# A change to a kernel

A Trainium2 kernel in Tile. Each change is traced through the code before it is run; then its result is given, and at the end why.

## The inputs

From the reference program:

~~~python
D_MODEL = 2048
BATCH = 1
SEQ = 256
DEPTH = 2
HEAD_DIM = 128
MIX_WIDTH = D_MODEL
A_HEADS = 4
A_NOPE = 128
A_ROPE = 64
A_V = 128
Q_LORA_RANK = 448
KV_LORA_RANK = 512
B_HEADS = 6
B_KV_HEADS = 2
B_GROUP = B_HEADS // B_KV_HEADS
GRID_W = 64
C_HEADS = 6
C_BRANCHES = ((128, 1), (512, 4), (2048, 16))
D_FF = 4 * D_MODEL
ROPE_THETA = 10000.0
Q_BLOCK = 128
EPS = 1e-6
NEG_INF = -1e30
IN_SIZES = (Q_LORA_RANK, KV_LORA_RANK, A_ROPE,
            B_HEADS * HEAD_DIM, B_KV_HEADS * HEAD_DIM, B_KV_HEADS * HEAD_DIM,
            C_HEADS * HEAD_DIM, C_HEADS * HEAD_DIM, C_HEADS * HEAD_DIM)
IN_WIDTH = sum(IN_SIZES)
OUT_SIZES = (A_HEADS * A_V, B_HEADS * HEAD_DIM, C_HEADS * HEAD_DIM)
kernel_name = "hymba_style_mla_gqa2d_dilated_encoder"
_drawn_inputs = setup_inputs
def setup_inputs(seed: int = 0) -> dict:
    key = jax.random.key(seed)
    ks = jax.random.split(key, 16)
    f32 = jnp.float32
    def nrm(k, shape, scale):
        return jax.random.normal(k, shape, f32) * scale
    def gain(k, shape):
        return 1.0 + 0.02 * jax.random.normal(k, shape, f32)
    return {
        "x": jax.random.normal(ks[0], (BATCH, SEQ, D_MODEL), f32),
        "ln1_g": gain(ks[1], (DEPTH, D_MODEL)),
        "w_in": nrm(ks[2], (DEPTH, D_MODEL, IN_WIDTH), D_MODEL ** -0.5),
        "g_q_a": gain(ks[3], (DEPTH, Q_LORA_RANK)),
        "w_uq": nrm(ks[4], (DEPTH, Q_LORA_RANK, A_HEADS * (A_NOPE + A_ROPE)), Q_LORA_RANK ** -0.5),
        "g_kv_a": gain(ks[5], (DEPTH, KV_LORA_RANK)),
        "w_ukv": nrm(ks[6], (DEPTH, KV_LORA_RANK, A_HEADS * (A_NOPE + A_V)), KV_LORA_RANK ** -0.5),
        "g_qn_b": gain(ks[7], (DEPTH, HEAD_DIM)),
        "g_kn_b": gain(ks[8], (DEPTH, HEAD_DIM)),
        "g_out": gain(ks[9], (DEPTH, MIX_WIDTH)),
        "w_out": nrm(ks[10], (DEPTH, MIX_WIDTH, D_MODEL), MIX_WIDTH ** -0.5),
        "ln2_g": gain(ks[11], (DEPTH, D_MODEL)),
        "w_ff1": nrm(ks[12], (DEPTH, D_MODEL, D_FF), D_MODEL ** -0.5),
        "w_ff2": nrm(ks[13], (DEPTH, D_FF, D_MODEL), D_FF ** -0.5),
        "ln_f_g": gain(ks[14], (D_MODEL,)),
    }
def setup_inputs(seed=0):
    import zlib
    import numpy as np
    out = dict(_drawn_inputs(seed))
    spreads = {}
    factors = {'g_q_a': 8.0,
     'g_kv_a': 4.593,
     'g_qn_b': 6.376,
     'g_kn_b': 6.73,
     'g_out': 2.99,
     'ln2_g': 3.117,
     'ln_f_g': 2.822}
    for name, (base, spread) in spreads.items():
        noise = np.random.default_rng([zlib.crc32(name.encode()), seed]).standard_normal(out[name].shape)
        drawn = base * np.exp(spread * noise) if base else spread * noise
        out[name] = __import__('jax').numpy.asarray(drawn.astype(out[name].dtype))
    for name, factor in factors.items():
        out[name] = (out[name] * factor).astype(out[name].dtype)
    return out
~~~

## The kernel

This version passes the check below. Parts that the changes do not touch are left out, as marked.

~~~python
import math
from collections import defaultdict
from contextlib import ExitStack
import concourse.bass as bass
import concourse.tile as tile
from concourse import mybir
from concourse.masks import make_identity
from concourse._compat import with_exitstack
F32 = mybir.dt.float32
F32R = mybir.dt.float32r
AF = mybir.ActivationFunctionType
ALU = mybir.AluOpType
AX = mybir.AxisListType
PSUM = bass.MemoryType.PSUM
P = 128
T = 256
D = 2048
KT = 16
DEPTH = 2
EPS = 1e-6
NG = 58
HL_BUFS = 5
RAW_BUFS = 3
WARM = 12
def split_chunks(u, n):
    if u == 0:
        return [512, 512, 1024]
    return [n] if n <= 1024 else [n // 2, n // 2]
GROUP = {"s": 0, "a": 0, "b": 0, "u": 1, "v": 0, "c": 0, "o": 2, "p": 2, "w": 2, "f": 3, "g": 4}
NGROUP = 5
def layer_units():
    names = [f"s{c}" for c in range(4)] + [f"a{m}" for m in range(4, 8)]
    names += ["b0", "b1", "un", "b2", "b3", "ur", "b4", "b5", "uk", "b6", "b7", "uv"]
    names += [f"v{k}" for k in range(8)]
    names += [f"c{m}" for m in range(12)]
# ... lines 36 to 38 left out
    for q in range(4):
        names += [f"f{16 * q + m}" for m in range(16)]
        names += [f"g{16 * q + m}" for m in range(16)]
    cols = {"ur": 1024, "o": 1024, "w": 1024}
    return [(n, cols.get(n, cols.get(n[0], 2048))) for n in names]
UNITS = layer_units()
POS = {n: i for i, (n, _) in enumerate(UNITS)}
# ... lines 46 to 56 left out
):
    nc = tc.nc
    pe, act, dve, pool, sp = nc.tensor, nc.scalar, nc.vector, nc.gpsimd, nc.sync
    ctx.enter_context(tc.manual_schedule())
    const = ctx.enter_context(tc.tile_pool(name="const", bufs=1))
    sb = ctx.enter_context(tc.tile_pool(name="sb", bufs=1))
    ps = ctx.enter_context(tc.tile_pool(name="ps", bufs=1, space=PSUM))
    uid = [0]
    def nm(s):
        uid[0] += 1
        return f"{s}_{uid[0]}"
    def ring(dt=F32):
        return sb.tile([P, 512], dt, tag="ring", name=nm("ring"), bufs=26)
    def hxt():
        return sb.tile([P, 512], F32R, tag="hx", name=nm("hx"), bufs=16)
    def t1k():
        return sb.tile([P, T], F32, tag="t", name=nm("t"), bufs=6)
    def z2():
        return sb.tile([P, 512], F32, tag="z2", name=nm("z2"), bufs=4)
    def stat(n):
        return sb.tile([P, n], F32, tag=f"st{n}", name=nm("st"), bufs=8)
    def accbank():
        return ps.tile([P, 512], F32, tag="acc", name=nm("acc"), bufs=4)
    def attbank():
        return ps.tile([P, 512], F32, tag="att", name=nm("att"), bufs=3)
# ... lines 82 to 100 left out
    def load_part(u, c0, c1):
        g, o, n = unit_src[u]
        if c0 == 0:
            raw_t[u] = sb.tile([P, 2048], F32, tag="raw", name=nm("raw"), bufs=RAW_BUFS)
        src = ws[g][o:o + P * n].rearrange("(p n) -> p n", n=n)
        sp.dma_start(out=raw_t[u][:, c0:c1], in_=src[:, c0:c1])
    def load_to(u):
        while loaded[0] < min(u, len(units)):
            load_part(loaded[0], 0, unit_src[loaded[0]][2])
            loaded[0] += 1
    def split_to(c):
        while splitted[0] < min(c, len(chunks)):
# ... lines 113 to 116 left out
            hi = sb.tile([P, 1024], F32R, tag="hi", name=nm("hi"), bufs=HL_BUFS)
            lo = sb.tile([P, 1024], F32R, tag="lo", name=nm("lo"), bufs=HL_BUFS)
# ... lines 119 to 124 left out
    ones = const.tile([P, P], F32, name="ones")
    pool.memset(ones, 1.0)
    small = ps.tile([P, 512], F32, name="small")
    for _ in range(WARM):
        pe.matmul(small[:, :P], ones, ones, start=True, stop=True)
    g_sb = const.tile([P, 2 * NG], F32, name="g_sb")
    act.dma_start(out=g_sb, in_=gains)
    warm = const.tile([P, 1], F32, name="warm")
    act.activation(out=warm, in_=ones[:, 0:1], func=AF.Exp)
    xt = [const.tile([P, D], F32, name=f"xt{tb}") for tb in range(2)]
# ... lines 135 to 137 left out
    for g in range(8):
        sp.dma_start(out=xf[g], in_=xfeat[g])
        if g == 0:
            load_part(*parts.pop(0))
# ... lines 142 to 144 left out
    ones_r = const.tile([P, P], F32R, name="ones_r")
    pool.tensor_copy(out=ones_r, in_=ones)
    ident = const.tile([P, P], F32, name="ident")
    make_identity(nc, ident)
    nhalf = const.tile([P, 16], F32, name="nhalf")
    pool.memset(nhalf, -0.5)
    def xc(tb, c):
        return xt[tb][:, c * 512:(c + 1) * 512]
    def gcol(l, base, k):
        c = l * NG + base + k
        return g_sb[:, c:c + 1]
    G_LN1, G_LN2, G_OUT, G_QA, G_KVA, G_QN, G_KN = 0, 16, 32, 48, 52, 56, 57
    def scaled_split(dst, src, g):
        act.activation(out=dst[:, :T], in_=src, func=AF.Copy, scale=g)
        dve.scalar_tensor_tensor(out=dst[:, T:], in0=src, scalar=g, in1=dst[:, :T].bitcast(F32),
                                 op0=ALU.mult, op1=ALU.subtract)
    def new_acc():
        return sb.tile([P, T], F32, tag="sacc", name=nm("sacc"), bufs=3)
    def add_sq(acc, src, first, n=P):
        if first:
            pool.tensor_tensor(out=acc[:n], in0=src, in1=src, op=ALU.mult)
            return
        s = sb.tile([P, 512], F32, tag="sq", name=nm("sq"), bufs=2)
        pool.tensor_tensor(out=s[:n, :T], in0=src, in1=src, op=ALU.mult)
        pool.tensor_tensor(out=acc[:n], in0=acc[:n], in1=s[:n, :T], op=ALU.add)
    nsum = [0]
    def sums_tile():
        nsum[0] += 1
        c = 16 * (nsum[0] % 8)
        return small[:, c:c + 16]
    def token_sums(b, col, src):
        for tb in range(2):
            pe.matmul(b[:, col + tb:col + tb + 1], src[:, tb * P:(tb + 1) * P], ones[:, 0:1],
                      start=True, stop=True)
    def rsqrt_mean(sums, n, w):
        ms = stat(w)
        r = stat(w)
        dve.tensor_scalar(out=ms, in0=sums, scalar1=1.0 / n, scalar2=EPS, op0=ALU.mult, op1=ALU.add)
        pool.tensor_tensor(out=r, in0=ms, in1=nhalf[:, :w], op=ALU.pow)
        return r
    def bcast_diag(r):
        d = sb.tile([P, 512], F32R, tag="sq", name=nm("diag"), bufs=2)
# ... lines 187 to 192 left out
        return d
    def bcast_mm(d, b=None):
        if b is None:
            b = small[:, T:]
        pe.matmul(b, ones_r, d[:, :T], start=True, stop=False)
        pe.matmul(b, ones_r, d[:, T:], start=False, stop=True)
        return b
    def bcast_copy(b):
        t = rb_tile()
        act.activation(out=t, in_=b, func=AF.Copy)
        return t
    def rb_tile():
        return sb.tile([P, T], F32, tag="rb", name=nm("rb"), bufs=2)
    def zevac(acc, dst):
        t = t1k()
        act.activation(out=t, in_=acc[:, T:], func=AF.Copy)
        dve.tensor_tensor(out=dst, in0=acc[:, :T], in1=t, op=ALU.add)
    def square_sum(dst, tb, c):
        s = sb.tile([P, 512], F32, tag="sq", name=nm("sq"), bufs=2)
        act.activation(out=s, in_=xc(tb, c), func=AF.Square, accum_out=dst[:, 4 * tb + c:4 * tb + c + 1])
    def total(ss):
        t = stat(2)
        dve.tensor_reduce(out=t, in_=ss.rearrange("p (t c) -> p t c", c=4), axis=AX.X, op=ALU.add)
        return t
    def x_transposes(c):
        banks = [attbank() for _ in range(2)]
        for k in range(4):
            for tb in range(2):
                pe.transpose(banks[k // 2][:, (k % 2) * T + tb * P:(k % 2) * T + (tb + 1) * P],
                             xt[tb][:, (4 * c + k) * P:(4 * c + k + 1) * P], ident)
        return banks
    def x_operands(c, banks, nst, gbase, nl):
        for k in range(4):
            d = hxt()
            scaled_split(d, banks[k // 2][:, (k % 2) * T:(k % 2 + 1) * T], gcol(nl, gbase, 4 * c + k))
            nst["hx"].append(d)
# ... lines 229 to 233 left out
    def wtile(i, t, w=P):
        o = t * w
        for c in unit_chunks[i]:
            n = chunks[c][2]
            if o < n:
                return hi_t[c][:, o:o + w], lo_t[c][:, o:o + w]
            o -= n
    def mm_tile(i, t0, srcs, acc):
        n = len(srcs)
        for k in range(n):
            h, lo = wtile(i, t0 + k)
            s = srcs[k]
            pe.matmul(acc, h, s, start=k == 0, stop=False)
            pe.matmul(acc[:, T:], lo, s[:, :T], start=False, stop=k == n - 1)
    def layer(l):
        base = l * per_layer
        st = layer_state[l]
        def at(name, pos, f, d=0):
            i = POS[name] if isinstance(name, str) else name
            sched[base + i + d, pos].append(f)
        def define(name, f, e):
            slot_pe[base + POS[name]], slot_ev[base + POS[name]] = f, e
        hx = st["hx"]
        def load_tables():
            st["ta"] = ring()
            act.dma_start(out=st["ta"], in_=tabs[0])
            st["tb"] = ring()
            act.dma_start(out=st["tb"], in_=tabs[1])
        def gain_tables():
            for k, gi in (("tbq", G_QN), ("tbk", G_KN)):
                t = ring()
                dve.tensor_scalar(out=t, in0=st["tb"], scalar1=gcol(l, gi, 0), scalar2=None, op0=ALU.mult)
                st[k] = t
        def rope32(z, tab):
            zc = z.rearrange("p (a t) -> p a t", t=T)
            t2 = z2()
            c = tab[:, 0:T].unsqueeze(1).to_broadcast([P, 2, T])
            s_ = tab[:, T:2 * T].unsqueeze(1).to_broadcast([P, 2, T])
            v2 = t2.rearrange("p (a t) -> p a t", t=T)
            for eng, d, s in ((dve, 96, 64), (pool, 0, 32), (pool, 32, 0), (pool, 64, 96)):
                eng.tensor_tensor(out=v2[d:d + 32], in0=zc[s:s + 32], in1=s_[s:s + 32], op=ALU.mult)
            pool.tensor_tensor(out=zc, in0=zc, in1=c, op=ALU.mult)
            return z, t2
        def rope_add(t1, t2):
            dve.tensor_tensor(out=t1, in0=t1, in1=t2, op=ALU.add)
            return t1
        def split_tile(z, eng):
            hi, lo = ring(F32R), ring(F32R)
            act.activation(out=hi, in_=z, func=AF.Copy)
            eng.tensor_tensor(out=lo, in0=z, in1=hi.bitcast(F32), op=ALU.subtract)
            return hi, lo
        def gemm_acc(name, t0, srcs, acc=None):
            if acc is None:
                acc = accbank()
            mm_tile(base + POS[name], t0, srcs, acc)
            return acc
        at("s1", "post", load_tables)
        at("s3", "post", gain_tables)
        def a_ev(m, acc):
            st["z", m] = t1k()
            zevac(acc, st["z", m])
        def a_hi(m):
            z = st["z", m]
            d = ring(F32R)
            st.setdefault("cq" if m < 4 else "ckv", []).append(d)
            g = gcol(l, G_QA, m) if m < 4 else gcol(l, G_KVA, m - 4)
            act.activation(out=d[:, :T], in_=z, func=AF.Copy, scale=g)
        def a_lo(m):
            z = st["z", m]
            d = st["cq"][m] if m < 4 else st["ckv"][m - 4]
            g = gcol(l, G_QA, m) if m < 4 else gcol(l, G_KVA, m - 4)
            dve.scalar_tensor_tensor(out=d[:, T:], in0=z, scalar=g, in1=d[:, :T].bitcast(F32),
                                     op0=ALU.mult, op1=ALU.subtract)
            if m == 3:
                st["kr"] = sb.tile([P, T], F32, tag="kr", name=nm("kr"), bufs=1)
# ... lines 309 to 321 left out
            def f():
                if c == 0:
                    st["accs"] = [accbank() for _ in range(4)]
                for k in range(4):
                    s = hx[4 * c + k]
                    for m in range(4):
                        h, lo = wtile(base + POS[f"s{c}"], 4 * k + m)
                        a = st["accs"][m]
                        pe.matmul(a, h, s, start=c + k == 0, stop=False)
                        pe.matmul(a[:, T:], lo, s[:, :T], start=False, stop=c + k == 6)
            def e():
                if c == 3:
                    for m in range(4):
                        a_ev(m, st["accs"][m])
            define(f"s{c}", f, e)
        def mk_a(m):
            def f():
                st["acc"] = gemm_acc(f"a{m}", 0, hx, attbank() if m < 6 else None)
            define(f"a{m}", f, lambda: a_ev(m, st["acc"]))
# ... lines 341 to 343 left out
        def sums(key, *srcs):
            def f():
                b = st["sum_" + key] = sums_tile()
                for i, s in enumerate(srcs):
                    token_sums(b, 2 * i, s())
            return f
        def diag(key):
            def f():
                st["diag"] = bcast_diag(st[key])
            return f
        def bmm():
            st["bc"] = bcast_mm(st["diag"])
        def bcp(key):
            def f():
                st[key] = bcast_copy(st["bc"])
            return f
        def r1_fin():
            r1 = st["r1"] = rsqrt_mean(total(st["ssx"]), D, 2)
            st["r1sq"], st["r1h"] = stat(2), stat(2)
            dve.tensor_tensor(out=st["r1sq"], in0=r1, in1=r1, op=ALU.mult)
            dve.tensor_scalar(out=st["r1h"], in0=r1, scalar1=1.0 / math.sqrt(128), scalar2=None, op0=ALU.mult)
        at("a7", "pre", r1_fin)
        at("b0", "pre", diag("r1"))
        at("b0", "ext", bmm)
        at("b1", "pre", bcp("r1b"))
        def kpe():
            z, ta = st["kr"], st["ta"]
            k = ring(F32R)
            t1, t2 = t1k(), t1k()
            pool.tensor_tensor(out=t1[64:128], in0=z[64:128], in1=ta[64:128, 0:T], op=ALU.mult)
            dve.tensor_tensor(out=t2[64:96], in0=z[96:128], in1=ta[96:128, T:], op=ALU.mult)
            dve.tensor_tensor(out=t2[96:128], in0=z[64:96], in1=ta[64:96, T:], op=ALU.mult)
            dve.tensor_tensor(out=t1[64:128], in0=t1[64:128], in1=t2[64:128], op=ALU.add)
            dve.tensor_tensor(out=t1[64:128], in0=t1[64:128], in1=st["r1b"][64:128], op=ALU.mult)
            dve.tensor_copy(out=t1[0:64], in_=t1[64:128])
            act.activation(out=k[:, :T], in_=t1, func=AF.Copy)
            dve.tensor_tensor(out=k[:, T:], in0=t1, in1=k[:, :T].bitcast(F32), op=ALU.subtract)
            st["kpe"] = k
        at("b1", "post", kpe)
        def rq_fin():
            b = st["sum_q"]
# ... lines 385 to 387 left out
            dve.scalar_tensor_tensor(out=t[:, 2:4], in0=b[:, 2:4], scalar=1.0 / 512, in1=st["r1sq"],
                                     op0=ALU.mult, op1=ALU.mult)
            dve.tensor_scalar(out=t, in0=t, scalar1=EPS, scalar2=None, op0=ALU.add)
            pool.tensor_tensor(out=r, in0=t, in1=nhalf[:, :4], op=ALU.pow)
            st["rq_r"] = r
        def rq_fin2():
            r = st["rq_r"]
            st["rqh"], st["rkv"] = stat(2), stat(2)
            dve.scalar_tensor_tensor(out=st["rqh"], in0=r[:, 0:2], scalar=1.0 / math.sqrt(192), in1=st["r1"],
                                     op0=ALU.mult, op1=ALU.mult)
            dve.tensor_tensor(out=st["rkv"], in0=r[:, 2:4], in1=st["r1"], op=ALU.mult)
        at("b0", "ext", sums("q", lambda: st["accq"], lambda: st["acckv"]))
        at("b1", "pre", rq_fin)
        at("b1", "post", rq_fin2)
        at("un", "pre", diag("rkv"))
        at("un", "ext", bmm)
        at("b2", "pre", bcp("rkvb"))
        def mk_b(m):
            def f():
                st["acc"] = gemm_acc(f"b{m}", 0, hx)
            def e():
                if m == 0:
                    st["bq"] = []
                    st["ssb"] = stat(16)
                if m % 2 == 0:
                    st["zb"] = z2()
                zevac(st["acc"], st["zb"][:, (m % 2) * T:(m % 2 + 1) * T])
            define(f"b{m}", f, e)
        for m in range(8):
            mk_b(m)
        def b_sq():
            s = st["sqb"] = sb.tile([P, 512], F32, tag="sq", name=nm("sq"), bufs=2)
            act.activation(out=s, in_=st["zb"], func=AF.Square)
        def b_rope(p):
            st["br", p] = rope32(st["zb"], st["tbq"] if p < 3 else st["tbk"])
        def b_rope2(p):
            z = rope_add(*st["br", p])
            if p < 3:
                st["bq"].append(split_tile(z, pool))
            else:
                st["zk"] = z
        def b_sum_copy(p):
            dve.tensor_copy(out=st["ssb"][:, 4 * p:4 * p + 4], in_=st["sum_b"][:, 0:4])
        for p, name in enumerate(("un", "ur", "uk", "uv")):
            at(name, "pre", b_sq)
            at(name, "mid", lambda p=p: b_rope(p))
            at(name, "pre", lambda p=p: b_rope2(p), 2)
            at(name, "ext", sums("b", lambda: st["sqb"], lambda: st["sqb"][:, T:]))
            at(name, "pre", lambda p=p: b_sum_copy(p), 1)
        def rb_fin():
            ssv = st["ssb"].rearrange("p (h t) -> p h t", t=2)
            t, r = stat(16), stat(16)
            tv = t.rearrange("p (h t) -> p h t", t=2)
            r1sq = st["r1sq"].unsqueeze(1).to_broadcast([P, 8, 2])
            dve.scalar_tensor_tensor(out=tv, in0=ssv, scalar=1.0 / 128, in1=r1sq, op0=ALU.mult, op1=ALU.mult)
            dve.tensor_scalar(out=t, in0=t, scalar1=EPS, scalar2=None, op0=ALU.add)
            pool.tensor_tensor(out=r, in0=t, in1=nhalf[:, :16], op=ALU.pow)
            st["rb_r"] = r
        def rb_fin2():
            rv = st["rb_r"].rearrange("p (h t) -> p h t", t=2)
            r1 = st["r1"].unsqueeze(1)
            rs = st["rbh"] = stat(16)
            rsv = rs.rearrange("p (h t) -> p h t", t=2)
            dve.scalar_tensor_tensor(out=rsv[:, 0:6], in0=rv[:, 0:6], scalar=1.0 / math.sqrt(128),
                                     in1=r1.to_broadcast([P, 6, 2]), op0=ALU.mult, op1=ALU.mult)
            dve.tensor_tensor(out=rsv[:, 6:8], in0=rv[:, 6:8], in1=r1.to_broadcast([P, 2, 2]), op=ALU.mult)
            st["rk0"], st["rk1"] = rs[:, 12:14], rs[:, 14:16]
        def kb_diag():
            st["kd"] = [bcast_diag(st["rk0"]), bcast_diag(st["rk1"])]
        def kb_mm():
            b = st["kb"] = accbank()
            for j in range(2):
                bcast_mm(st["kd"][j], b[:, j * T:(j + 1) * T])
        def kb_scale():
            dve.tensor_tensor(out=st["zk"], in0=st["kb"], in1=st["zk"], op=ALU.mult)
            st["bq"].append(split_tile(st["zk"], dve))
        at("v0", "pre", rb_fin)
        at("v1", "pre", rb_fin2)
        at("v1", "mid", kb_diag)
        at("v1", "ext", kb_mm)
        at("v2", "pre", kb_scale)
        def un_pe():
            st["accs"] = [gemm_acc("un", 4 * h, st["cq"], attbank() if h < 2 else None) for h in range(4)]
        def un_ev(j):
            d = st["zq", j] = sb.tile([P, 512], F32, tag="pp", name=nm("zq"), bufs=5)
            for k in range(2):
                zevac(st["accs"][2 * j + k], d[:, k * T:(k + 1) * T])
        def un_split(j):
            st.setdefault("qn", []).append(split_tile(st["zq", j], pool))
        def ur_pe():
            st["accs"] = [gemm_acc("ur", 4 * j, st["cq"]) for j in range(2)]
        def ur_ev():
            st["zr"] = z2()
            for k in range(2):
                zevac(st["accs"][k], st["zr"][:, k * T:(k + 1) * T])
        def ur_rope():
            st["qrr"] = rope32(st["zr"], st["ta"])
        def ur_rope2():
            st["qr"] = split_tile(rope_add(*st["qrr"]), dve)
        def uk_pe():
            st["accs"] = [gemm_acc("uk", 4 * h, st["ckv"], attbank() if h < 2 else None) for h in range(4)]
        def uk_ev(j):
            d = st["zq", j] = sb.tile([P, 512], F32, tag="pp", name=nm("zq"), bufs=5)
            for k in range(2):
                s = d[:, k * T:(k + 1) * T]
                zevac(st["accs"][2 * j + k], s)
                pool.tensor_tensor(out=s, in0=s, in1=st["rkvb"], op=ALU.mult)
        def uk_split(j):
            st.setdefault("kn", []).append(split_tile(st["zq", j], pool))
        def v_mm(name, srcs, k0, kt, accs=None, n=4):
            for k in range(n):
                h, lo = wtile(base + POS[name], k, 512)
                s = srcs[k0 + k]
                first, last = k0 + k == 0, k0 + k == kt - 1
                for tb in range(2):
                    a = (accs or st["accv"])[tb]
                    sh = s[:, tb * P:(tb + 1) * P]
                    sl = s[:, T + tb * P:T + (tb + 1) * P]
                    pe.matmul(a, sh, h, start=first, stop=False)
                    pe.matmul(a, sh, lo, start=False, stop=False)
                    pe.matmul(a, sl, h, start=False, stop=last)
        def v_ev(scale):
            vs = [(ring(F32R), ring(F32R)) for _ in range(2)]
            for tb in range(2):
                act.activation(out=vs[tb][0], in_=st["accv"][tb], func=AF.Copy, scale=scale[:, tb:tb + 1])
            for tb in range(2):
                dve.scalar_tensor_tensor(out=vs[tb][1], in0=st["accv"][tb], scalar=scale[:, tb:tb + 1],
                                         in1=vs[tb][0].bitcast(F32), op0=ALU.mult, op1=ALU.subtract)
            return vs
        def uv_pe():
            st["accv"] = [accbank(), accbank()]
            v_mm("uv", st["ckv"], 0, 4)
        def uv_ev():
            st["va"] = v_ev(st["rkv"])
        define("un", un_pe, lambda: un_ev(1))
        at("un", "post", lambda: un_ev(0))
        for j in range(2):
            at("b2", "mid", lambda j=j: un_split(j))
            at("b6", "mid", lambda j=j: uk_split(j))
        define("ur", ur_pe, ur_ev)
        define("uk", uk_pe, lambda: uk_ev(1))
        at("uk", "post", lambda: uk_ev(0))
        define("uv", uv_pe, uv_ev)
        at("b5", "mid", ur_rope)
        at("b6", "pre", ur_rope2)
        def mk_v(k):
            def f():
                if k % 4 == 0:
                    st["accv"] = [accbank(), accbank()]
                v_mm(f"v{k}", hx, (k % 4) * 4, 16)
            def e():
                if k % 4 == 3:
                    st.setdefault("v", []).append(v_ev(st["r1"]))
            define(f"v{k}", f, e)
        for k in range(8):
            mk_v(k)
        def c_tables():
            src = ring()
            act.dma_start(out=src, in_=tabs[2])
            st["tc"] = src
            st["mask"] = ring()
            act.dma_start(out=st["mask"], in_=tabs[3])
        def c_tables2():
            st["cc"], st["sc"] = ring(), ring()
            for t, o in ((st["cc"], 0), (st["sc"], T)):
                src = st["tc"][:, o:o + T]
                dve.tensor_copy(out=t[:, :T], in_=src)
                dve.tensor_tensor(out=t[:, T:], in0=src, in1=st["r1b"], op=ALU.mult)
        at("uv", "post", c_tables)
        at("v2", "post", c_tables2)
        def mk_c(m):
            def f():
                st["acc"] = gemm_acc(f"c{m}", 0, hx)
            def e():
                if m == 0:
                    st["cqk"] = []
                if m % 2 == 0:
                    st["zc"] = z2()
                zevac(st["acc"], st["zc"][:, (m % 2) * T:(m % 2 + 1) * T])
            define(f"c{m}", f, e)
        def c_rope(h):
            z = st["zc"]
            t2 = z2()
            for eng, d, s in ((dve if h == 5 else pool, 0, 64), (pool, 64, 0)):
                eng.tensor_tensor(out=t2[d:d + 64], in0=z[s:s + 64], in1=st["sc"][s:s + 64], op=ALU.mult)
            pool.tensor_tensor(out=z, in0=z, in1=st["cc"], op=ALU.mult)
            st["crr"] = z, t2
        def c_rope2():
            st["crr"] = rope_add(*st["crr"])
        def c_rope3():
            st["cqk"].append(split_tile(st["crr"], pool))
        for m in range(12):
            mk_c(m)
        for h in range(6):
            at(POS["c0"] + 2 * h + 2, "pre" if h == 5 else "mid", lambda h=h: c_rope(h))
            at(POS["c0"] + 2 * h + 2, "post", c_rope2)
            at(POS["c0"] + 2 * h + 3, "pre", c_rope3)
        def mm3(o, a, b, asl, bsl, start, stop):
            pe.matmul(o, a[0][asl], b[0][bsl], start=start, stop=False)
            pe.matmul(o, a[0][asl], b[1][bsl], start=False, stop=False)
            pe.matmul(o, a[1][asl], b[0][bsl], start=False, stop=stop)
        def s_mm(g, h, hs):
            b = hs["s"] = attbank()
            every = slice(None)
            for tb in range(2):
                o = b[:, tb * T:(tb + 1) * T]
                def cols(c0, n=P):
                    return slice(c0, c0 + n)
                if g == "A":
                    c0 = (h % 2) * T
                    r = slice((h % 2) * 64, (h % 2) * 64 + 64)
                    kp = st["kpe"]
                    mm3(o, st["qn"][h // 2], st["kn"][h // 2], (every, cols(c0 + tb * P)), (every, cols(c0, T)),
                        True, False)
                    mm3(o, st["qr"], (kp[:, :T], kp[:, T:]), (r, cols((h // 2) * T + tb * P)), (r, cols(0, T)),
                        False, True)
                elif g == "B":
                    mm3(o, st["bq"][h // 2], st["bq"][3], (every, cols((h % 2) * T + tb * P)),
                        (every, cols((h // 3) * T, T)), True, True)
                else:
                    mm3(o, st["cqk"][h], st["cqk"][h], (every, cols(tb * P)), (every, cols(T, T)), True, True)
        def s_max(g, h, hs):
            p = hs["p"] = sb.tile([P, 512], F32, tag="pp", name=nm("p"), bufs=5)
# ... lines 611 to 626 left out
        def s_exp(hs):
            den = hs["den"] = stat(2)
            sc = hs["sc"]
            for tb in range(2):
                act.activation(out=hs["p"][:, tb * T:(tb + 1) * T], in_=hs["src"][:, tb * T:(tb + 1) * T],
                               func=AF.Exp, bias=hs["nb"][:, tb:tb + 1],
                               scale=1.0 if sc is None else sc[:, tb:tb + 1], accum_out=den[:, tb:tb + 1])
        def s_norm(hs):
            rec = stat(2)
            dve.reciprocal(out=rec, in_=hs["den"])
            for tb in range(2):
                o = hs["p"][:, tb * T:(tb + 1) * T]
                dve.tensor_scalar(out=o, in0=o, scalar1=rec[:, tb:tb + 1], scalar2=None, op0=ALU.mult)
        def transp(hs):
            b = hs["tb"] = attbank()
            p = hs["p"]
            for kb in range(2):
                for tb in range(2):
                    pe.transpose(b[:, kb * T + tb * P:kb * T + (tb + 1) * P],
                                 p[:, tb * T + kb * P:tb * T + (kb + 1) * P], ident)
        def t_copy(hs):
            hi, lo = hs["pt"] = [sb.tile([P, 512], F32R, tag="pp", name=nm("pt"), bufs=5) for _ in range(2)]
            act.activation(out=hi, in_=hs["tb"], func=AF.Copy)
            dve.tensor_tensor(out=lo, in0=hs["tb"], in1=hi.bitcast(F32), op=ALU.subtract)
        def pv_mm(g, h, hs):
            b = hs["pv"] = attbank()
            every = slice(None)
            for kb in range(2):
                if g == "A":
                    v, c = st["va"][kb], h
                elif g == "B":
                    v, c = st["v"][0][kb], h // 3
                else:
                    v, c = st["v"][(2 + h) // 4][kb], (2 + h) % 4
                mm3(b[:, :T], v, hs["pt"], (every, slice(c * P, (c + 1) * P)), (every, slice(kb * T, (kb + 1) * T)),
                    kb == 0, kb == 1)
        def o_ev(g, h, hs):
            o = sb.tile([P, T], F32, tag="o", name=nm("o"), bufs=6)
            act.activation(out=o, in_=hs["pv"][:, :T], func=AF.Copy)
            if h == 0:
                st["o" + g] = []
                st["acc" + g] = new_acc()
            add_sq(st["acc" + g], o, h == 0)
            st["o" + g].append(o)
        heads = [("A", h, POS["b7"] + h) for h in range(4)]
        heads += [("B", h, POS["v2"] + h) for h in range(6)]
        heads += [("C", h, POS["c3"] + 2 * h) for h in range(6)]
        for (g, h, s) in heads:
            hs = {}
            at(s + 3, "ext", lambda g=g, h=h, hs=hs: pv_mm(g, h, hs))
            at(s + 2, "ext", lambda hs=hs: transp(hs))
            at(s, "ext", lambda g=g, h=h, hs=hs: s_mm(g, h, hs))
            at(s + 4, "pre", lambda g=g, h=h, hs=hs: o_ev(g, h, hs))
            at(s + 3, "pre", lambda hs=hs: t_copy(hs))
            at(s + 1, "pre", lambda g=g, h=h, hs=hs: s_max(g, h, hs))
            at(s + 1, "mid", lambda hs=hs: s_exp(hs))
            at(s + 1, "mid", lambda hs=hs: s_norm(hs))
        def grp_fin(g, n):
            st["r" + g] = rsqrt_mean(st["sum_" + g][:, 0:2], n, 2)
        def grp_mix(g, h, kt):
            o = st["o" + g][h]
            dve.scalar_tensor_tensor(out=o, in0=o, scalar=gcol(l, G_OUT, kt), in1=st["rb" + g], op0=ALU.mult,
                                     op1=ALU.mult)
            d = ring(F32R)
            act.activation(out=d[:, :T], in_=o, func=AF.Copy)
            pool.tensor_tensor(out=d[:, T:], in0=o, in1=d[:, :T].bitcast(F32), op=ALU.subtract)
            st.setdefault("mixed", {})[kt] = d
        for (g, name, n, k0, per) in (("A", "v5", 4, 0, 2), ("B", "c3", 6, 4, 2), ("C", "o5", 6, 10, 3)):
            s = POS[name]
            at(s, "ext", sums(g, lambda g=g: st["acc" + g]))
            at(s + 1, "pre", lambda g=g, n=n: grp_fin(g, n * P))
            d = 1 if g == "B" else 0
            at(s + 1 + d, "pre" if d else "post", diag("r" + g))
            at(s + 1 + d, "ext", bmm)
            at(s + 2 + d, "pre", bcp("rb" + g))
            for h in range(n):
                at(s + 2 + d + h // per, "post", lambda g=g, h=h, kt=k0 + h: grp_mix(g, h, kt))
        st2 = {"hx": [], "ssx": stat(8)}
        nxt = layer_state[l + 1] if l + 1 < DEPTH else final_state
        def add_out(accs, c):
            for tb in range(2):
                dve.tensor_tensor(out=xc(tb, c), in0=accs[tb], in1=xc(tb, c), op=ALU.add)
            for tb in range(2):
                square_sum(st2["ssx"], tb, c)
        def turn(name, d, c):
            box = []
            at(name, "ext", lambda: box.extend(x_transposes(c)), d)
            at(name, "pre", lambda: x_operands(c, box, st2, G_LN2, l), d + 1)
        def mk_o(i):
            c, kp = (i // 5, i % 5) if i < 10 else ((i - 10) // 3, 5 + (i - 10) % 3)
            name = f"o{i}" if i < 10 else f"w{i - 10}"
            def f():
                if kp == 0:
                    st["acco", c] = [accbank(), accbank()]
                mixed = [st["mixed"].get(k) for k in range(16)]
                v_mm(name, mixed, 2 * kp, 16, st["acco", c], 2)
# ... lines 723 to 727 left out
            def f():
                if j == 0:
                    st["acco", c] = [accbank(), accbank()]
                v_mm(f"p{i}", [st["mixed"][k] for k in range(16)], 4 * j, 16, st["acco", c])
# ... lines 732 to 740 left out
            def f():
                if i == 0:
                    acc = st2["acc", m] = accbank()
                    for k in range(KT):
                        if k == 10:
                            x_operands(3, x_transposes(3), st2, G_LN2, l)
                        h, lo = wtile(base + POS["f0"], k)
                        s = st2["hx"][k]
                        pe.matmul(acc, h, s, start=k == 0, stop=False)
                        pe.matmul(acc[:, T:], lo, s[:, :T], start=False, stop=k == KT - 1)
                    return
                st2["acc", m] = gemm_acc(f"f{i}", 0, st2["hx"])
# ... lines 753 to 764 left out
        def r2_fin():
            ms = stat(2)
            dve.tensor_scalar(out=ms, in0=total(st2["ssx"]), scalar1=1.0 / D, scalar2=EPS, op0=ALU.mult, op1=ALU.add)
            st["r2sq"] = stat(2)
            dve.reciprocal(out=st["r2sq"], in_=ms)
# ... lines 770 to 773 left out
            def f():
                if j == 0:
                    st["accg"] = [accbank(), accbank()]
                v_mm(f"g{i}", st2["u"], 4 * j, 16, st["accg"])
# ... lines 778 to 802 left out
    def load_gfin():
        for c in range(4):
            gf.append(ring())
            act.dma_start(out=gf[c], in_=gfin[c * 512:(c + 1) * 512].partition_broadcast(P))
    def scale_out(c):
        for tb in range(2):
            dve.tensor_tensor(out=xc(tb, c), in0=xc(tb, c), in1=gf[c], op=ALU.mult)
# ... lines 810 to 815 left out
    def first_x(m):
        d = hxt()
        scaled_split(d, xf[m // 2][:, (m % 2) * T:(m % 2 + 1) * T], gcol(0, G_LN1, m))
        st0["hx"].append(d)
    def load_x():
        for tb in range(2):
            act.dma_start(out=xt[tb], in_=xtok[tb])
    def first_squares(c):
        for tb in range(2):
            square_sum(st0["ssx"], tb, c)
# ... lines 826 to 832 left out
    for i, m0 in ((0, 8), (1, 12)):
        for m in range(m0, m0 + 4):
            sched[i, "pre" if m < m0 + 2 else "mid"].append(lambda m=m: first_x(m))
    def run(i, pos):
        for f in sched.pop((i, pos), ()):
            f()
# ... lines 839 to 852 left out
    for tb in range(2):
        dve.scalar_tensor_tensor(out=xc(tb, 3), in0=xc(tb, 3), scalar=r[:, tb:tb + 1], in1=gf[3], op0=ALU.mult,
                                 op1=ALU.mult)
        act.activation(out=xt[tb][:, :512], in_=xt[tb][:, :512], func=AF.Copy, scale=r[:, tb:tb + 1])
        dve.tensor_scalar(out=xt[tb][:, 512:1536], in0=xt[tb][:, 512:1536], scalar1=r[:, tb:tb + 1], scalar2=None,
                          op0=ALU.mult)
        sp.dma_start(out=out[tb][:, 1536:], in_=xc(tb, 3))
        act.dma_start(out=out[tb][:, :512], in_=xc(tb, 0))
        sp.dma_start(out=out[tb][:, 512:1536], in_=xt[tb][:, 512:1536])
def _tables():
    import numpy as np
    def inv(dim):
        e = -np.arange(0, dim, 2, dtype=np.float32) / np.float32(dim)
        return np.power(10000.0, e.astype(np.float64)).astype(np.float32)
    pos = np.arange(T, dtype=np.float32)
    row = np.repeat(np.arange(T // 64, dtype=np.float32), 64)
    col = np.tile(np.arange(64, dtype=np.float32), T // 64)
    p = np.arange(P)
    def cs(ang, second):
        a = ang.astype(np.float64)
        s = np.sin(a)
        s[second] = -s[second]
        return np.concatenate([np.cos(a), s], axis=1).astype(np.float32)
    i64 = inv(64)[p % 32][:, None]
    ta = cs(i64 * pos[None, :], p % 64 >= 32)
    tb = cs(i64 * np.where((p < 64)[:, None], row[None, :], col[None, :]).astype(np.float32), p % 64 >= 32)
    tcc = cs(inv(128)[p % 64][:, None] * pos[None, :], p >= 64)
    i = np.arange(T)[:, None]
    j = np.arange(T)[None, :]
    d = j - i
    cnt = np.zeros((T, T))
    for w, dil in ((128, 1), (512, 4), (2048, 16)):
        cnt += (d % dil == 0) & (np.abs(d) // dil <= w // (2 * dil))
    mk = np.where(cnt > 0, np.log(np.maximum(cnt, 1)), -1e30).astype(np.float32)
    mk = np.concatenate([mk[:P], mk[P:]], axis=1)
    return np.ascontiguousarray(np.stack([ta, tb, tcc, mk]))
def _weights(inp):
    import numpy as np
    parts = [[] for _ in range(DEPTH * NGROUP)]
    def mcols(w, starts, kt):
        blk = [w[:, s:s + P].reshape(kt, P, P).transpose(1, 0, 2).reshape(P, kt * P) for s in starts]
        return np.concatenate(blk, axis=1)
    def rows(w, r0, c, kt):
        blk = w[r0:r0 + kt * P, c * 512:(c + 1) * 512]
        return blk.reshape(kt, P, 512).transpose(1, 0, 2).reshape(P, kt * 512)
    def put_in(g, a):
        parts[g].append(np.ascontiguousarray(a).reshape(-1))
    for l in range(DEPTH):
        win, wuq, wukv = inp["w_in"][l], inp["w_uq"][l], inp["w_ukv"][l]
# ... lines 902 to 909 left out
        for name, n in UNITS:
            kind = name[0]
            i = int(name[1:]) if kind != "u" else 0
            def put(a, g=l * NGROUP + GROUP[kind]):
                put_in(g, a)
# ... lines 915 to 930 left out
            elif kind == "v":
                blk = vcat[(i % 4) * 512:(i % 4 + 1) * 512, (i // 4) * 512:(i // 4 + 1) * 512]
                put(blk.reshape(4, P, 512).transpose(1, 0, 2).reshape(P, 2048))
            elif kind == "o":
                put(rows(wo, i % 5 * 256, i // 5, 2))
# ... lines 936 to 944 left out
def _gains(inp):
    import numpy as np
    cols = []
    for l in range(DEPTH):
        cols += [inp["ln1_g"][l].reshape(16, P).T, inp["ln2_g"][l].reshape(16, P).T,
                 inp["g_out"][l].reshape(16, P).T]
        qa = inp["g_q_a"][l]
        cols.append(np.concatenate([qa, np.zeros(64, qa.dtype)]).reshape(4, P).T)
        cols.append(inp["g_kv_a"][l].reshape(4, P).T)
        cols += [inp["g_qn_b"][l].reshape(P, 1), inp["g_kn_b"][l].reshape(P, 1)]
    return np.ascontiguousarray(np.concatenate(cols, axis=1))
def kernel(**inputs):
    import numpy as np
    import concourse.bacc as bacc
    from concourse.bass_utils import run_bass_kernel_spmd
    inp = {k: np.asarray(v) for k, v in inputs.items()}
    x = inp["x"][0]
    arrays = {
        "xtok": np.ascontiguousarray(x.reshape(2, P, D)),
        "xfeat": np.ascontiguousarray(x.T.reshape(8, 2, P, T).transpose(0, 2, 1, 3).reshape(8, P, 2 * T)),
        "gfin": np.ascontiguousarray(inp["ln_f_g"]),
        "gains": _gains(inp),
        "tabs": _tables(),
    }
    for i, w in enumerate(_weights(inp)):
        arrays[f"w{i}"] = w
    nc = bacc.Bacc("TRN2", target_bir_lowering=False, num_devices=1)
    a = {n: nc.dram_tensor(f"in_{n}_dram", v.shape, mybir.dt.from_np(v.dtype), kind="ExternalInput").ap()
         for n, v in arrays.items()}
    o = nc.dram_tensor("out_0_dram", (2, P, D), F32, kind="ExternalOutput").ap()
    ws = [a[f"w{i}"] for i in range(DEPTH * NGROUP)]
    with tile.TileContext(nc) as tc:
        kernel_body(tc, a["xtok"], a["xfeat"], a["gfin"], ws, a["gains"], a["tabs"], o)
    r = run_bass_kernel_spmd(nc, [{f"in_{n}_dram": v for n, v in arrays.items()}], core_ids=[0])
    o = r.results[0]["out_0_dram"].reshape(1, T, D)
    return np.ascontiguousarray(o)
~~~

## The check

Each version is built for the chip and then run in the instruction-level simulator with its race detector on. The run must end, and the outputs must be finite and agree with the reference within bounds. A version can fail by a data race, a semaphore race, a deadlock, NaN or inf, wrong values, a read of memory that it has not written, or a refusal by the build. The simulator fills memory that was never written with NaN and refuses most reads of bytes that still belong to an earlier tile. Tile gives a tile its slot at its first write; tiles of one tag take their slots in the order in which the code first writes them, while other ready work may be reordered; a deadlock over slots is found when the kernel is built.

## Change 1, to the kernel above

~~~diff
--- before.py
+++ after.py
@@ -18,7 +18,7 @@
 KT = 16
 DEPTH = 2
 EPS = 1e-6
-NG = 58
+NG = 60
 HL_BUFS = 5
 RAW_BUFS = 3
 WARM = 12
@@ -153,7 +153,7 @@
     def gcol(l, base, k):
         c = l * NG + base + k
         return g_sb[:, c:c + 1]
-    G_LN1, G_LN2, G_OUT, G_QA, G_KVA, G_QN, G_KN = 0, 16, 32, 48, 52, 56, 57
+    G_LN1, G_LN2, G_OUT, G_QA, G_KVA, G_QN, G_KN, G_QNS, G_KNS = 0, 16, 32, 48, 52, 56, 57, 58, 59
     def scaled_split(dst, src, g):
         act.activation(out=dst[:, :T], in_=src, func=AF.Copy, scale=g)
         dve.scalar_tensor_tensor(out=dst[:, T:], in0=src, scalar=g, in1=dst[:, :T].bitcast(F32),
@@ -260,27 +260,33 @@
             st["tb"] = ring()
             act.dma_start(out=st["tb"], in_=tabs[1])
         def gain_tables():
-            for k, gi in (("tbq", G_QN), ("tbk", G_KN)):
+            for k, gi, gs in (("tbq", G_QN, G_QNS), ("tbk", G_KN, G_KNS)):
                 t = ring()
-                dve.tensor_scalar(out=t, in0=st["tb"], scalar1=gcol(l, gi, 0), scalar2=None, op0=ALU.mult)
+                for h, g in ((0, gi), (T, gs)):
+                    dve.tensor_scalar(out=t[:, h:h + T], in0=st["tb"][:, h:h + T], scalar1=gcol(l, g, 0),
+                                      scalar2=None, op0=ALU.mult)
                 st[k] = t
-        def rope32(z, tab):
-            zc = z.rearrange("p (a t) -> p a t", t=T)
-            t2 = z2()
-            c = tab[:, 0:T].unsqueeze(1).to_broadcast([P, 2, T])
-            s_ = tab[:, T:2 * T].unsqueeze(1).to_broadcast([P, 2, T])
-            v2 = t2.rearrange("p (a t) -> p a t", t=T)
-            for eng, d, s in ((dve, 96, 64), (pool, 0, 32), (pool, 32, 0), (pool, 64, 96)):
-                eng.tensor_tensor(out=v2[d:d + 32], in0=zc[s:s + 32], in1=s_[s:s + 32], op=ALU.mult)
-            pool.tensor_tensor(out=zc, in0=zc, in1=c, op=ALU.mult)
-            return z, t2
+        def swap(z, w):
+            zs = z2()
+            for a in range(0, P, 2 * w):
+                sp.dma_start(out=zs[a:a + w], in_=z[a + w:a + 2 * w])
+                sp.dma_start(out=zs[a + w:a + 2 * w], in_=z[a:a + w])
+            return z, zs
+        def rope(z, zs, c, s_):
+            for t, f in ((z, c), (zs, s_)):
+                if len(f.shape) == 3:
+                    t = t.rearrange("p (a t) -> p a t", t=T)
+                dve.tensor_tensor(out=t, in0=t, in1=f, op=ALU.mult)
+        def rope_tab(z, zs, tab):
+            rope(z, zs, tab[:, 0:T].unsqueeze(1).to_broadcast([P, 2, T]),
+                 tab[:, T:2 * T].unsqueeze(1).to_broadcast([P, 2, T]))
         def rope_add(t1, t2):
             dve.tensor_tensor(out=t1, in0=t1, in1=t2, op=ALU.add)
             return t1
-        def split_tile(z, eng):
+        def split_tile(z):
             hi, lo = ring(F32R), ring(F32R)
             act.activation(out=hi, in_=z, func=AF.Copy)
-            eng.tensor_tensor(out=lo, in0=z, in1=hi.bitcast(F32), op=ALU.subtract)
+            dve.tensor_tensor(out=lo, in0=z, in1=hi.bitcast(F32), op=ALU.subtract)
             return hi, lo
         def gemm_acc(name, t0, srcs, acc=None):
             if acc is None:
@@ -370,10 +376,10 @@
             z, ta = st["kr"], st["ta"]
             k = ring(F32R)
             t1, t2 = t1k(), t1k()
-            pool.tensor_tensor(out=t1[64:128], in0=z[64:128], in1=ta[64:128, 0:T], op=ALU.mult)
+            dve.tensor_tensor(out=t1[64:128], in0=z[64:128], in1=ta[64:128, 0:T], op=ALU.mult)
             dve.tensor_tensor(out=t2[64:96], in0=z[96:128], in1=ta[96:128, T:], op=ALU.mult)
             dve.tensor_tensor(out=t2[96:128], in0=z[64:96], in1=ta[64:96, T:], op=ALU.mult)
-            dve.tensor_tensor(out=t1[64:128], in0=t1[64:128], in1=t2[64:128], op=ALU.add)
+            dve.tensor_tensor(out=t1[64:128], in0=t1[64:128], in1=t2[64:128], op=ALU.subtract)
             dve.tensor_tensor(out=t1[64:128], in0=t1[64:128], in1=st["r1b"][64:128], op=ALU.mult)
             dve.tensor_copy(out=t1[0:64], in_=t1[64:128])
             act.activation(out=k[:, :T], in_=t1, func=AF.Copy)
@@ -412,6 +418,8 @@
                 if m % 2 == 0:
                     st["zb"] = z2()
                 zevac(st["acc"], st["zb"][:, (m % 2) * T:(m % 2 + 1) * T])
+                if m % 2:
+                    st["br", m // 2] = swap(st["zb"], 32)
             define(f"b{m}", f, e)
         for m in range(8):
             mk_b(m)
@@ -419,18 +427,18 @@
             s = st["sqb"] = sb.tile([P, 512], F32, tag="sq", name=nm("sq"), bufs=2)
             act.activation(out=s, in_=st["zb"], func=AF.Square)
         def b_rope(p):
-            st["br", p] = rope32(st["zb"], st["tbq"] if p < 3 else st["tbk"])
+            rope_tab(*st["br", p], st["tbq"] if p < 3 else st["tbk"])
         def b_rope2(p):
             z = rope_add(*st["br", p])
             if p < 3:
-                st["bq"].append(split_tile(z, pool))
+                st["bq"].append(split_tile(z))
             else:
                 st["zk"] = z
         def b_sum_copy(p):
             dve.tensor_copy(out=st["ssb"][:, 4 * p:4 * p + 4], in_=st["sum_b"][:, 0:4])
         for p, name in enumerate(("un", "ur", "uk", "uv")):
             at(name, "pre", b_sq)
-            at(name, "mid", lambda p=p: b_rope(p))
+            at(name, "post", lambda p=p: b_rope(p))
             at(name, "pre", lambda p=p: b_rope2(p), 2)
             at(name, "ext", sums("b", lambda: st["sqb"], lambda: st["sqb"][:, T:]))
             at(name, "pre", lambda p=p: b_sum_copy(p), 1)
@@ -460,7 +468,7 @@
                 bcast_mm(st["kd"][j], b[:, j * T:(j + 1) * T])
         def kb_scale():
             dve.tensor_tensor(out=st["zk"], in0=st["kb"], in1=st["zk"], op=ALU.mult)
-            st["bq"].append(split_tile(st["zk"], dve))
+            st["bq"].append(split_tile(st["zk"]))
         at("v0", "pre", rb_fin)
         at("v1", "pre", rb_fin2)
         at("v1", "mid", kb_diag)
@@ -473,17 +481,19 @@
             for k in range(2):
                 zevac(st["accs"][2 * j + k], d[:, k * T:(k + 1) * T])
         def un_split(j):
-            st.setdefault("qn", []).append(split_tile(st["zq", j], pool))
+            st.setdefault("qn", []).append(split_tile(st["zq", j]))
         def ur_pe():
             st["accs"] = [gemm_acc("ur", 4 * j, st["cq"]) for j in range(2)]
         def ur_ev():
             st["zr"] = z2()
             for k in range(2):
                 zevac(st["accs"][k], st["zr"][:, k * T:(k + 1) * T])
+        def ur_swap():
+            st["qrr"] = swap(st["zr"], 32)
         def ur_rope():
-            st["qrr"] = rope32(st["zr"], st["ta"])
+            rope_tab(*st["qrr"], st["ta"])
         def ur_rope2():
-            st["qr"] = split_tile(rope_add(*st["qrr"]), dve)
+            st["qr"] = split_tile(rope_add(*st["qrr"]))
         def uk_pe():
             st["accs"] = [gemm_acc("uk", 4 * h, st["ckv"], attbank() if h < 2 else None) for h in range(4)]
         def uk_ev(j):
@@ -491,9 +501,9 @@
             for k in range(2):
                 s = d[:, k * T:(k + 1) * T]
                 zevac(st["accs"][2 * j + k], s)
-                pool.tensor_tensor(out=s, in0=s, in1=st["rkvb"], op=ALU.mult)
+                dve.tensor_tensor(out=s, in0=s, in1=st["rkvb"], op=ALU.mult)
         def uk_split(j):
-            st.setdefault("kn", []).append(split_tile(st["zq", j], pool))
+            st.setdefault("kn", []).append(split_tile(st["zq", j]))
         def v_mm(name, srcs, k0, kt, accs=None, n=4):
             for k in range(n):
                 h, lo = wtile(base + POS[name], k, 512)
@@ -528,7 +538,8 @@
         define("uk", uk_pe, lambda: uk_ev(1))
         at("uk", "post", lambda: uk_ev(0))
         define("uv", uv_pe, uv_ev)
-        at("b5", "mid", ur_rope)
+        at("b5", "mid", ur_swap)
+        at("uk", "mid", ur_rope)
         at("b6", "pre", ur_rope2)
         def mk_v(k):
             def f():
@@ -564,24 +575,22 @@
                 if m % 2 == 0:
                     st["zc"] = z2()
                 zevac(st["acc"], st["zc"][:, (m % 2) * T:(m % 2 + 1) * T])
+                if m % 2:
+                    st["crr", m // 2] = swap(st["zc"], 64)
             define(f"c{m}", f, e)
         def c_rope(h):
-            z = st["zc"]
-            t2 = z2()
-            for eng, d, s in ((dve if h == 5 else pool, 0, 64), (pool, 64, 0)):
-                eng.tensor_tensor(out=t2[d:d + 64], in0=z[s:s + 64], in1=st["sc"][s:s + 64], op=ALU.mult)
-            pool.tensor_tensor(out=z, in0=z, in1=st["cc"], op=ALU.mult)
-            st["crr"] = z, t2
-        def c_rope2():
-            st["crr"] = rope_add(*st["crr"])
-        def c_rope3():
-            st["cqk"].append(split_tile(st["crr"], pool))
+            rope(*st["crr", h], st["cc"], st["sc"])
+        def c_rope2(h):
+            st["crr", h] = rope_add(*st["crr", h])
+        def c_rope3(h):
+            st["cqk"].append(split_tile(st["crr", h]))
         for m in range(12):
             mk_c(m)
         for h in range(6):
-            at(POS["c0"] + 2 * h + 2, "pre" if h == 5 else "mid", lambda h=h: c_rope(h))
-            at(POS["c0"] + 2 * h + 2, "post", c_rope2)
-            at(POS["c0"] + 2 * h + 3, "pre", c_rope3)
+            d = 1 if h == 5 else 0
+            at(POS["c0"] + 2 * h + 2 + d, "pre" if d else "post", lambda h=h: c_rope(h))
+            at(POS["c0"] + 2 * h + 2 + d, "pre" if d else "post", lambda h=h: c_rope2(h))
+            at(POS["c0"] + 2 * h + 3 + d, "pre", lambda h=h: c_rope3(h))
         def mm3(o, a, b, asl, bsl, start, stop):
             pe.matmul(o, a[0][asl], b[0][bsl], start=start, stop=False)
             pe.matmul(o, a[0][asl], b[1][bsl], start=False, stop=False)
@@ -666,11 +675,15 @@
             if h == 0:
                 st["o" + g] = []
                 st["acc" + g] = new_acc()
-            add_sq(st["acc" + g], o, h == 0)
+                act.activation(out=st["acc" + g], in_=hs["pv"][:, :T], func=AF.Square)
+            else:
+                s = sb.tile([P, 512], F32, tag="sq", name=nm("sq"), bufs=2)
+                act.activation(out=s[:, :T], in_=hs["pv"][:, :T], func=AF.Square)
+                pool.tensor_tensor(out=st["acc" + g], in0=st["acc" + g], in1=s[:, :T], op=ALU.add)
             st["o" + g].append(o)
         heads = [("A", h, POS["b7"] + h) for h in range(4)]
         heads += [("B", h, POS["v2"] + h) for h in range(6)]
-        heads += [("C", h, POS["c3"] + 2 * h) for h in range(6)]
+        heads += [("C", h, POS["c3"] + 2 * h + (h == 5)) for h in range(6)]
         for (g, h, s) in heads:
             hs = {}
             at(s + 3, "ext", lambda g=g, h=h, hs=hs: pv_mm(g, h, hs))
@@ -691,7 +704,7 @@
             act.activation(out=d[:, :T], in_=o, func=AF.Copy)
             pool.tensor_tensor(out=d[:, T:], in0=o, in1=d[:, :T].bitcast(F32), op=ALU.subtract)
             st.setdefault("mixed", {})[kt] = d
-        for (g, name, n, k0, per) in (("A", "v5", 4, 0, 2), ("B", "c3", 6, 4, 2), ("C", "o5", 6, 10, 3)):
+        for (g, name, n, k0, per) in (("A", "v5", 4, 0, 2), ("B", "c3", 6, 4, 2), ("C", "o6", 6, 10, 3)):
             s = POS[name]
             at(s, "ext", sums(g, lambda g=g: st["acc" + g]))
             at(s + 1, "pre", lambda g=g, n=n: grp_fin(g, n * P))
@@ -874,9 +887,9 @@
         s[second] = -s[second]
         return np.concatenate([np.cos(a), s], axis=1).astype(np.float32)
     i64 = inv(64)[p % 32][:, None]
-    ta = cs(i64 * pos[None, :], p % 64 >= 32)
-    tb = cs(i64 * np.where((p < 64)[:, None], row[None, :], col[None, :]).astype(np.float32), p % 64 >= 32)
-    tcc = cs(inv(128)[p % 64][:, None] * pos[None, :], p >= 64)
+    ta = cs(i64 * pos[None, :], p % 64 < 32)
+    tb = cs(i64 * np.where((p < 64)[:, None], row[None, :], col[None, :]).astype(np.float32), p % 64 < 32)
+    tcc = cs(inv(128)[p % 64][:, None] * pos[None, :], p < 64)
     i = np.arange(T)[:, None]
     j = np.arange(T)[None, :]
     d = j - i
@@ -951,7 +964,8 @@
         qa = inp["g_q_a"][l]
         cols.append(np.concatenate([qa, np.zeros(64, qa.dtype)]).reshape(4, P).T)
         cols.append(inp["g_kv_a"][l].reshape(4, P).T)
-        cols += [inp["g_qn_b"][l].reshape(P, 1), inp["g_kn_b"][l].reshape(P, 1)]
+        qk = [inp["g_qn_b"][l].reshape(P, 1), inp["g_kn_b"][l].reshape(P, 1)]
+        cols += qk + [g.reshape(2, 2, 32, 1)[:, ::-1].reshape(P, 1) for g in qk]
     return np.ascontiguousarray(np.concatenate(cols, axis=1))
 def kernel(**inputs):
     import numpy as np
~~~

### Trace

1. The hunks in order.
   - `NG` goes from 58 to 60: `g_sb` widens from 116 to 120 columns, 16 bytes a partition.
   - `G_QNS, G_KNS` = 58, 59.
   - `gain_tables` scales the two halves of each table separately.
   - `rope32` becomes `swap` (SP DMAs into a `z2` tile, bufs 4), `rope`, `rope_tab`; `split_tile` always uses `dve`.
   - `kpe`: one multiply moves to `dve`, the add becomes a subtract.
   - `mk_b`: odd m calls `swap`. `b_rope` moves from mid to post.
   - `ur_swap` at b5 mid, `ur_rope` at uk mid.
   - `uk_ev` multiply, `un_split`, `uk_split` move to `dve`.
   - `mk_c` odd m calls `swap`; `c_rope` moves, head 5 one unit later.
   - `o_ev` squares on `act` from PSUM, tags `sacc` and `sq`.
   - C head 5 starts one unit later; the C group finishes from `o6`.
   - `_tables` signs flip; `_gains` gets two swapped columns.

2. Gains. Does the array width match? Per layer: 16+16+16+4+4+2+2 = 60, so the second layer starts at column 60 and `l * NG + 58` is the swapped q gain. `reshape(2, 2, 32, 1)[:, ::-1]` exchanges the 32-row halves inside each 64 rows, so row 0 holds g[32], row 96 holds g[64]. `t[:, h:h + T]` for h = 0 and 256 writes all 512 columns. Closed.

3. Rotation signs. Before, row d took z[s]·s_[s] with the sine negated where s%64 ≥ 32. Now row d takes zs[d]·s_[d], negated where d%64 < 32. For d = 0: zs[0] = z[32], factor −sin: the same product. For d = 32: z[0]·(+sin). Frequencies use p%32, and the row/column choice uses p < 64, so both halves of a swap share an angle. With gain, row d needs g[swap(d)], which column 58 or 59 supplies. For C, `p < 64` is negated and the swap width is 64; `r1b` varies by token only, so multiplying it by the destination row is equal. Values agree.

4. `kpe` still indexes the sine by source: `t2[64:96]` = z[96:128]·ta[96:128], now +sin, and `t2[96:128]` = z[64:96]·(−sin). `t1 - t2` gives −z·sin in the first half and +z·sin in the second, as before. The two inputs of each of these Vector instructions start at one quadrant.

5. `swap` coverage. With w = 32, a = 0, 64: destinations 0–31, 32–63, 64–95, 96–127, all 128 rows by 512 columns. With w = 64, a = 0 only: 0–63 and 64–127. Source z has both halves evacuated: the call follows `zevac` for odd m, or `ur_ev`. F32 to F32 SBUF copies from SP need no cast, and each side steps partitions in dim 0 only. `zs` is fully written before `rope` reads it.

6. Could `rope` overwrite z in place while the DMA still reads it? The Trainium skill says DMA order comes only from the completion semaphore. These are ordinary accesses to tiles, so Tile records the DMA's read of z and its write of zs, and puts waits before `dve.tensor_tensor(out=t, in0=t, in1=f...)`. `b_sq` only reads z on ACT, and the in-place write waits for it too. No unordered pair is visible.

7. `z2` slots, four. Is there a first write that waits for a release later in the program? The order of hooks is partly hidden, but `diag` in post and `bmm` in ext of one unit imply post before ext, and `b_sq` in un pre implies b1's evacuation is earlier.
   - b0: z0; b1: zs0; b2: z1 (3 live). b3 pre: `b_rope2(0)` and its split end z0 and zs0. b3: zs1 (2 live).
   - ur: zr (3). b4: z for pair 2 (4). b5 pre: `b_rope2(1)` ends z1, zs1 (2).
   - b5 mid: zs for ur (3). b5 evacuation: zs for pair 2 (4). In either order the total is 4.
   - b6 pre: `ur_rope2` ends two (2). b6: z3 (3). b7 pre ends pair 2 (1). b7: zs3 (2). v1 pre ends zs3; `zk` lasts to v2 pre.
   - c0: z; c1: zs; c2: next z (at most 3); c2 post adds, c3 pre splits; c3: zs. The last pair, c10 and c11, ends at o2 pre.
   Never above 4, so no cycle from this tag.

8. SP queue. Could a swap waiting for an evacuation block a weight load that the evacuation needs? The evacuation of b1 depends on b1's matmuls, which depend on splits of chunks whose loads were issued earlier in program order. Later loads are merely delayed. Lines of `split_to` and the main loop are left out, so this rests on dependencies running backward in the program, as those of `wtile` do: it looks up `hi_t[c]` already made.

9. Producers before readers. `st["br", 0]` is made at b1's evacuation, read at un post and b3 pre; `st["br", 3]` at b7, read at uv post and v1 pre, and `zk` is read at v2 pre. `st["qrr"]` is made at b5 mid, read at uk mid and b6 pre, before `s_mm` for A0 at b7. `st["crr", 0]` at c1, roped at c2 post, split at c3 pre, used at c3 ext. For h = 4: c10 post, c11 pre, c11 ext. For h = 5: c11 evacuation, o1 pre, o2 pre; its `s_mm` is at c3+11 = o2 ext. All names exist in time.

10. C tail. Head 5: `s_max` o3 pre, `transp` o4, `t_copy` o5 pre, `pv_mm` o5 ext, `o_ev` o6 pre. `sums` is at o6 ext, so `accC` is complete. Fin o7 pre, diag o7 post, bmm o7 ext, copy o8 pre, mixes kt 10–12 at o8 post and 13–15 at o9 post. `mk_o` takes kt 10, 11 at w0 and 12, 13 at w1. The exact unit list is left out; `i < 10` for o and `w{i - 10}` after place w0 behind o9, so the operands exist.

11. Banks and tags there. At o2 ext, `pv_mm` of head 4 and `s_mm` of head 5 each take an `att` bank; two of three. `pp`: head 4's pt pair plus head 5's p is below 5. Both `act` reads of `hs["pv"]` precede the bank's reuse through Tile's release. The `sq` tile's first 256 columns are written and exactly those read by the Pool add; `sacc` gets a full 256-column write at h = 0.

12. `ring`, 26 slots, with tables living a little longer. After uv: kpe 1, bq 6, qn 4, qr 2, kn 4, va 4 = 21 even without crediting finished heads; two c tables make 23. By v2, A heads 0–3 have run their scores, freeing 11, before bq3 and cc/sc come. At o2: ten mixed, four v, the mask, two of cqk. Room remains.

13. Engine legality. Pool work moved to `dve` has SBUF operands of equal start partition; `act` Square reads PSUM and writes SBUF, which ScalarE may. `pool.tensor_tensor` in `o_ev` touches SBUF only. `to_broadcast([P, 2, T])` inputs match the rearranged 3-D z; `st["sc"]` is 2-D and skips the rearrange.

14. Weighing up. No fault was found. The riskiest new access is the SBUF-to-SBUF DMA into a `z2` tile with z rewritten in place afterwards; the tile dependencies and the count of at most 4 live tiles in step 7 close it. What is unseen is the main loop's hook order and the unit list. The forecast is a pass.

Verdict before the run: it passes the check (chance of passing: 85 in 100).

### Result

The version passed the check. It also gave the right result on a Trainium2 chip.

## Why change 1 passed

A near version deadlocked:

~~~text
DeadlockException: Deadlock detected!
Tile z2_220_1063 (needed by I-1066, InstTensorTensor from kernel.py::209) is waiting for a slot of tag 'z2' of pool 'sb' (bufs=4); all of that tag's slots are held by z2_193_917, z2_204_972, z2_213_1009, z2_216_1016.
Tile raw_227_1109 (needed by I-1110, InstDMACopy from kernel.py::106) is waiting for a slot of tag 'raw' of pool 'sb' (bufs=3); all of that tag's slots are held by raw_192_915, raw_202_967, raw_212_1005.
If the tiles on a line above must be live at the same time, raise bufs= for their tag or give some of them another tag.
  line 988, in kernel: with tile.TileContext(nc) as tc:
~~~

From that version to this one:

~~~diff
--- before.py
+++ after.py
@@ -489,4 +489,5 @@
             for k in range(2):
                 zevac(st["accs"][k], st["zr"][:, k * T:(k + 1) * T])
+        def ur_swap():
             st["qrr"] = swap(st["zr"], 32)
         def ur_rope():
@@ -538,5 +539,6 @@
         at("uk", "post", lambda: uk_ev(0))
         define("uv", uv_pe, uv_ev)
-        at("b5", "mid", ur_rope)
+        at("b5", "mid", ur_swap)
+        at("uk", "mid", ur_rope)
         at("b6", "pre", ur_rope2)
         def mk_v(k):
~~~

The tightest place is tag `z2`, four slots. Every rotated pair needs a second full tile (`t2` in the old `rope32`, now the copy that `swap` writes), and the RoPE of `ur` falls between pairs 1 and 2 of b. When b4 is evacuated, pair 1 still holds its tile and its swapped copy, because `b_rope2(1)` runs only at b5 `pre`. `zr` is the third tile and b4's own `zb` the fourth.

The line that keeps this right is `at("b5", "mid", ur_swap)`: the copy of `zr` is first written after b5 `pre` has released two tiles. The count then is `zr`, b4's tile, the copy of `zr` and pair 2's copy, again four. `ur_rope2` at b6 `pre` frees two before b6 asks.

The near version called `swap` inside `ur_ev`. By the code, the four holders in the message are likely pair 1's two tiles, `zr` and its copy, and the waiting `InstTensorTensor` I-1066 is likely the add in `zevac` for b4. The Vector add and the split's subtract of `b_rope2(1)`, which would free pair 1, come later in the program. The `raw` line of the message is likely a consequence: loads wait on splits behind the stall.

The rule is the check's own: tiles of a tag get slots at first write in program order, and a cycle is refused at build.

The trace in hindsight. Step 7 decided it: it counts 3 tiles at `ur`, 4 at b4, 2 after b5 `pre` and at most 4 at b5, which recounts correctly and is exactly the place where the near version broke. The result settles the doubts over the hidden hook order and unit list, on which steps 7, 8 and 10 partly rested; step 8's argument about the main loop was an inference from `wtile`, not read from the loop. Step 9 also takes o0 to follow c11, from left-out lines of `layer_units`. The right result on the chip bears out the SBUF-to-SBUF copies and the in-place multiplies of step 6.

To carry over. When the second tile of a rotation is first written earlier, from a small shared tag, count the live tiles at each first write against the releases that come earlier in program order, above all where another user of the tag is interleaved between two pairs.
